# A change to a kernel

A Trainium2 kernel in Tile. Each change is traced through the code before it is run; then its result is given, and at the end why.

## The inputs

From the reference program:

~~~python
D_MODEL = 1024
BATCH = 1
SEQ = 256
DEPTH = 1
MOBA_HEADS = 8
MOBA_HEAD_DIM = 64
MOBA_WIDTH = MOBA_HEADS * MOBA_HEAD_DIM
MOBA_BLOCK = 256
MOBA_TOPK = 3
MOBA_Q_CHUNK = 16
ROPE_THETA = 10000.0
GLA_HEADS = 4
GLA_DK = D_MODEL // 4
GLA_DV = D_MODEL // 2
GLA_HEAD_K = GLA_DK // GLA_HEADS
GLA_HEAD_V = GLA_DV // GLA_HEADS
GLA_GATE_RANK = 16
GLA_GATE_NORM = 16.0
GLA_CHUNK = 64
N_BRANCH = 2
RMS_EPS = 1e-6
NEG_INF = -1e30
IN_SPLITS = (
    MOBA_WIDTH, MOBA_WIDTH, MOBA_WIDTH, MOBA_WIDTH,
    GLA_DK, GLA_DK, GLA_DV, GLA_DV,
    GLA_GATE_RANK,
    D_MODEL, D_MODEL,
)
N_IN = sum(IN_SPLITS)
kernel_name = "hybrid_moba_gla_gated_merge"
_drawn_inputs = setup_inputs
def setup_inputs(seed: int = 0) -> dict:
    key = jax.random.key(seed)
    ks = jax.random.split(key, 11)
    nrm = jax.random.normal
    return {
        "x": nrm(ks[0], (BATCH, SEQ, D_MODEL), jnp.float32),
        "norm_in_g": 1.0 + 0.01 * nrm(ks[1], (DEPTH, D_MODEL), jnp.float32),
        "w_in": nrm(ks[2], (DEPTH, D_MODEL, N_IN), jnp.float32) * D_MODEL ** -0.5,
        "b_merge": 0.01 * nrm(ks[3], (DEPTH, N_BRANCH, D_MODEL), jnp.float32),
        "w_gla_fg2": nrm(ks[4], (DEPTH, GLA_GATE_RANK, GLA_DK), jnp.float32) * GLA_GATE_RANK ** -0.5,
        "b_gla_fg": 0.1 * nrm(ks[5], (DEPTH, GLA_DK), jnp.float32),
        "gla_norm_g": 1.0 + 0.01 * nrm(ks[6], (DEPTH, GLA_HEAD_V), jnp.float32),
        "w_proj_a": nrm(ks[7], (DEPTH, MOBA_WIDTH, D_MODEL), jnp.float32) * MOBA_WIDTH ** -0.5,
        "w_proj_b": nrm(ks[8], (DEPTH, GLA_DV, D_MODEL), jnp.float32) * GLA_DV ** -0.5,
        "w_out": nrm(ks[9], (DEPTH, D_MODEL, D_MODEL), jnp.float32) * D_MODEL ** -0.5,
        "norm_f_g": 1.0 + 0.01 * nrm(ks[10], (D_MODEL,), jnp.float32),
    }
def setup_inputs(seed=0):
    import zlib
    import numpy as np
    out = dict(_drawn_inputs(seed))
    spreads = {}
    factors = {'norm_in_g': 8.0,
     'b_merge': 43.487,
     'b_gla_fg': 4.095,
     'gla_norm_g': 60.027,
     'norm_f_g': 34.052}
    for name, (base, spread) in spreads.items():
        noise = np.random.default_rng([zlib.crc32(name.encode()), seed]).standard_normal(out[name].shape)
        drawn = base * np.exp(spread * noise) if base else spread * noise
        out[name] = __import__('jax').numpy.asarray(drawn.astype(out[name].dtype))
    for name, factor in factors.items():
        out[name] = (out[name] * factor).astype(out[name].dtype)
    return out
~~~

## The kernel

This version passes the check below. Lines that stand in the diff are not repeated here, as marked.

~~~python
from contextlib import ExitStack
import numpy as np
import concourse.bass as bass
import concourse.tile as tile
from concourse import mybir
from concourse.masks import make_identity
# ... lines 7 to 12 stand in the diff
AX = mybir.AxisListType
PSUM = bass.MemoryType.PSUM
P = 128
S = 256
NT = S // P
D = 1024
KD = D // P
H = 8
DH = 64
HP = H // 2
GH = 4
GDV = 128
CH = 64
NC = S // CH
LEVELS = (32, 16, 8, 4, 2, 1)
NL = len(LEVELS)
EPS = 1e-6
NEG = -1e30
C_MQ, C_MK, C_MV, C_MG = 0, 512, 1024, 1536
C_GQ, C_GV, C_GG, C_FG, C_GA, C_GB = 2048, 2560, 3072, 3584, 3600, 4624
RANK = 16
def constants():
    half = DH // 2
    inv = (1.0 / (10000.0 ** (np.arange(half, dtype=np.float32) / np.float32(half)))).astype(np.float32)
    ang = np.arange(S, dtype=np.float32)[:, None] * inv[None, :]
    cos, sin = np.cos(ang).astype(np.float32), np.sin(ang).astype(np.float32)
    rope = np.concatenate([cos, cos, -sin, sin], axis=1)
    i = np.arange(P)
    causal = np.zeros((P, 2 * P), np.float32)
    causal[:, P:] = np.where(i[None, :] <= i[:, None], 0.0, NEG)
    t = np.arange(CH)
    w = np.zeros((CH, NL + 2, CH), np.float32)
    masks = np.zeros((CH, NL + 1, CH), np.int32)
    for n, step in enumerate(LEVELS):
        ref = (t // (2 * step)) * 2 * step + step - 1
        upper = t % (2 * step) >= step
        q = (t[:, None] > ref[None, :]) & (t[:, None] <= t[None, :])
        k = (t[:, None] > t[None, :]) & (t[:, None] <= ref[None, :])
        w[:, n] = np.where(upper[None, :], q, k)
        same = (t[:, None] // (2 * step)) == (t[None, :] // (2 * step))
        masks[:, n] = same & ~upper[:, None] & upper[None, :]
    w[:, NL] = t[:, None] <= t[None, :]
    w[:, NL + 1] = t[:, None] > t[None, :]
    masks[:, NL] = np.eye(CH)
    w = w.reshape(CH, -1)
    masks = masks.reshape(CH, -1)
    return {
        "rope": rope,
        "causal": causal,
        "sums": np.concatenate([w, w]),
        "masks": np.concatenate([masks, masks]),
    }
@with_exitstack
def layer(ctx, tc, x, norm_in_g, w_in, b_merge, w_fg2, b_fg, gla_g, w_pa, w_pb, w_out, norm_f_g,
# ... lines 67 to 212 stand in the diff
    KS = one.tile([P, 2, NC, CH], F32, name="KS")
    QP = one.tile([P, 2, NC, CH], F32, name="QP")
    K128 = one.tile([P, 2, P], F32, name="K128")
    Q128 = one.tile([P, 2, P], F32, name="Q128")
# ... lines 217 to 231 stand in the diff
        a = work.tile([P, NT, 256], F32, name="fa", tag="t512", bufs=4)
        g = work.tile([P, NT, 256], F32, name="fgg", tag="t512", bufs=4)
        nc.vector.tensor_scalar(g, fg, 0.0, None, op0=OP.min)
        nc.vector.scalar_tensor_tensor(a, g, 2.0, fg, op0=OP.mult, op1=OP.subtract)
        nc.scalar.activation(a, a, AF.Exp)
# ... lines 237 to 278 stand in the diff
            for l in ls:
                for g, (t, ct) in enumerate(order):
# ... lines 281 to 292 stand in the diff
                yield 1
        ready.add("levels")
# ... lines 295 to 314 stand in the diff
                oo = o[:, h * P:(h + 1) * P]
                if t:
                    mm(oo, AT2[:, h % 2, h // 2, :], vals["GV"][:, 0, h * P:(h + 1) * P], start=True, stop=False)
                mm(oo, ATf[:, h % 2, t * 2 + h // 2, :], vals["GV"][:, t, h * P:(h + 1) * P], start=(t == 0), stop=True)
            sq = work.tile([P, 512], F32, name="sq", tag="t512", bufs=4)
            s4 = work.tile([P, 4], F32, name="s4")
            ob = work.tile([P, 512], F32, name="ob")
            nc.scalar.activation(sq, o, AF.Square)
            nc.vector.tensor_reduce(s4, sq.rearrange("p (h e) -> p h e", h=GH), axis=AX.X, op=OP.add)
            nc.vector.tensor_scalar(s4, s4, 1.0 / GDV, EPS, op0=OP.mult, op1=OP.add)
            nc.gpsimd.tensor_tensor(s4, s4, mhalf, op=OP.pow)
            for h in range(GH):
# ... lines 327 to 434 stand in the diff
            for t in range(NT):
                b = work.tile([P, 512], F32, name="rotb", tag="t512", bufs=4)
# ... lines 437 to 572 stand in the diff
            out_mm(t, n, 1)
            ns = slice(n * 512, (n + 1) * 512)
            nc.vector.tensor_add(y[:, t, ns], po[t, n], xt[:, t, ns])
            nc.scalar.activation(junk[:, ns], y[:, t, ns], AF.Square, accum_out=fss[:, t, n:n + 1])
        nc.vector.tensor_add(frs[:, t:t + 1], fss[:, t, 0:1], fss[:, t, 1:2])
        nc.vector.tensor_scalar(frs[:, t:t + 1], frs[:, t:t + 1], 1.0 / D, EPS, op0=OP.mult, op1=OP.add)
        nc.gpsimd.tensor_tensor(frs[:, t:t + 1], frs[:, t:t + 1], mhalf[:, :1], op=OP.pow)
        for n in range(2):
            ns = slice(n * 512, (n + 1) * 512)
            nc.vector.scalar_tensor_tensor(y[:, t, ns], y[:, t, ns], frs[:, t:t + 1], nfb[:, ns],
                                           op0=OP.mult, op1=OP.mult)
            nc.sync.dma_start(out[t * P:(t + 1) * P, ns], y[:, t, ns])
_INS = ["x", "norm_in_g", "w_in", "b_merge", "w_gla_fg2", "b_gla_fg", "gla_norm_g", "w_proj_a", "w_proj_b",
        "w_out", "norm_f_g"]
_ROWS = ("b_gla_fg", "gla_norm_g", "norm_f_g")
def kernel(**inputs):
    import concourse.bacc as _bacc
    from concourse.bass_utils import run_bass_kernel_spmd as _run
    nc = _bacc.Bacc("TRN2", target_bir_lowering=False, num_devices=1)
    arrays, args = {}, []
    def given(name, a):
        arrays[f"in_{name}_dram"] = a
        args.append(nc.dram_tensor(f"in_{name}_dram", a.shape, mybir.dt.from_np(a.dtype), kind="ExternalInput").ap())
    for name in _INS:
        a = np.ascontiguousarray(inputs[name])
        if name == "norm_f_g":
            a = a[None]
        elif name not in _ROWS:
            a = a[0]
        given(name, np.ascontiguousarray(a))
    for name, a in constants().items():
        given(name, np.ascontiguousarray(a))
    args.append(nc.dram_tensor("out_0_dram", (S, D), F32, kind="ExternalOutput").ap())
    with tile.TileContext(nc) as tc:
        layer(tc, *args)
    r = _run(nc, [arrays], core_ids=[0])
    return r.results[0]["out_0_dram"].reshape(1, S, D)
~~~

## The check

Each version is built for the chip and then run in the instruction-level simulator with its race detector on. The run must end, and the outputs must be finite and agree with the reference within bounds. A version can fail by a data race, a semaphore race, a deadlock, NaN or inf, wrong values, a read of memory that it has not written, or a refusal by the build. The simulator fills memory that was never written with NaN and refuses most reads of bytes that still belong to an earlier tile. Tile gives a tile its slot at its first write; tiles of one tag take their slots in the order in which the code first writes them, while other ready work may be reordered; a deadlock over slots is found when the kernel is built.

## Change 1, to the kernel above

~~~diff
--- before.py
+++ after.py
@@ -7,6 +7,7 @@
 from concourse._compat import with_exitstack
 F32 = mybir.dt.float32
 F32R = mybir.dt.float32r
+BF16 = mybir.dt.bfloat16
 I32 = mybir.dt.int32
 AF = mybir.ActivationFunctionType
 OP = mybir.AluOpType
@@ -67,146 +68,176 @@
           rope, causal, sums, masks, out):
     nc = tc.nc
     one = ctx.enter_context(tc.tile_pool(name="one", bufs=1))
-    ring = ctx.enter_context(tc.tile_pool(name="ring", bufs=3))
+    ring = ctx.enter_context(tc.tile_pool(name="ring", bufs=4))
     work = ctx.enter_context(tc.tile_pool(name="work", bufs=2))
     psum = ctx.enter_context(tc.tile_pool(name="psum", bufs=4, space=PSUM))
     ctx.enter_context(tc.manual_schedule())
-    mm = nc.tensor.matmul
+    clock = [0.0]
+    def mm(out, lhsT, rhs, start, stop):
+        nc.tensor.matmul(out, lhsT, rhs, start=start, stop=stop)
+        n = out.free_size() / 2400
+        clock[0] += n if rhs.dtype == F32R else 4 * n
+    def transpose(out, in_, identity):
+        nc.tensor.transpose(out, in_, identity)
+        clock[0] += 0.11
     def f32(ap):
         return ap.bitcast(F32)
-    def acc(name):
-        return psum.tile([P, 512], F32, name=name, tag="acc")
+    def flat(ap):
+        return ap.rearrange("p a b -> p (a b)")
+    def bank(name, tag="acc", bufs=4):
+        return psum.tile([P, 512], F32, name=name, tag=tag, bufs=bufs)
     def small(name):
-        return psum.tile([P, 512], F32, name=name, tag="small")
+        return bank(name, "small", 3)
+    chunks = []
+    groups = []
+    def group(kind, name, src, c0, n, nk, step=2):
+        ids = []
+        if kind == "F":
+            parts = [(c0 + p, 256, k0, 4) for p in range(0, n, 256) for k0 in range(0, nk, 4)]
+        else:
+            parts = [(c0, n, k0, step) for k0 in range(0, nk, step)]
+        for c, w, k0, k in parts:
+            ids.append(len(chunks))
+            chunks.append(dict(src=src, c0=c, n=w, k0=k0, nk=k))
+        groups.append(dict(kind=kind, name=name, ids=ids, nk=nk))
+    group("K", "mg", w_in, C_MG, 512, KD, 1)
+    group("G", "gg", w_in, C_GG, 528, KD)
+    group("F", "gqk", w_in, C_GQ, 512, KD)
+    group("T", "mq", w_in, C_MQ, 512, KD)
+    group("T", "mk", w_in, C_MK, 512, KD)
+    group("T", "mv", w_in, C_MV, 512, KD)
+    group("T", "gv", w_in, C_GV, 512, KD)
+    for n, c in (("ga", C_GA), ("gb", C_GB)):
+        for h in range(2):
+            group("F", f"{n}{h}", w_in, c + h * 512, 512, KD)
+    for h in range(2):
+        group("F", f"pa{h}", w_pa, h * 512, 512, 4)
+        group("F", f"pb{h}", w_pb, h * 512, 512, 4)
+    for h in range(2):
+        group("O", f"o{h}", w_out, h * 512, 512, KD)
+    WMAX = 1056
+    loaded = [0]
+    done = [0]
+    def load_to(n):
+        while loaded[0] < min(len(chunks), n):
+            c = chunks[loaded[0]]
+            size = c["nk"] * c["n"]
+            raw = ring.tile([P, WMAX], F32, name="raw", bufs=6)
+            c["raw"] = raw[:, :size]
+            nc.sync.dma_start(
+                c["raw"].rearrange("p (k n) -> p k n", n=c["n"]),
+                c["src"][c["k0"] * P:(c["k0"] + c["nk"]) * P, c["c0"]:c["c0"] + c["n"]].rearrange(
+                    "(k p) n -> p k n", p=P),
+            )
+            loaded[0] += 1
+    def split_to(n):
+        while done[0] < min(len(chunks), n):
+            c = chunks[done[0]]
+            size = c["nk"] * c["n"]
+            hi = ring.tile([P, WMAX], F32R, name="hi", bufs=4)
+            lo = ring.tile([P, WMAX], F32R, name="lo", bufs=4)
+            nc.scalar.copy(hi[:, :size], c["raw"])
+            nc.vector.tensor_sub(lo[:, :size], c["raw"], f32(hi[:, :size]))
+            c["hi"] = hi[:, :size].rearrange("p (k n) -> p k n", n=c["n"])
+            c["lo"] = lo[:, :size].rearrange("p (k n) -> p k n", n=c["n"])
+            done[0] += 1
+    def prefetch(i):
+        load_to(i + 5)
+        split_to(i + 3)
     xt = one.tile([P, NT, D], F32, name="xt")
-    for t in range(NT):
-        nc.sync.dma_start(xt[:, t, :], x[t * P:(t + 1) * P, :])
+    xr = x.rearrange("(t p) d -> p t d", p=P)
     vrow = one.tile([32, P], F32, name="vrow")
     nc.scalar.dma_start(vrow[0:8, :], norm_in_g.rearrange("(k p) -> k p", p=P))
+    nc.sync.dma_start(xt[:, :, :512], xr[:, :, :512])
     nc.scalar.dma_start(vrow[8:24, :], b_merge.rearrange("n (k p) -> (n k) p", p=P))
-    ident = one.tile([P, P], F32, name="ident")
-    make_identity(nc, ident)
-    mhalf = one.tile([P, 4], F32, name="mhalf")
-    nc.gpsimd.memset(mhalf, -0.5)
-    chunks = []
-    def chunk(src, c0, n, k0, nk, loads=None):
-        chunks.append(dict(src=src, c0=c0, n=n, k0=k0, nk=nk))
-        return len(chunks) - 1
-    groups = []
-    def group(kind, name, src, c0, n, nk, pieces, by="k"):
-        ids = []
-        if by == "k":
-            step = nk // pieces
-            for p in range(pieces):
-                ids.append(chunk(src, c0, n, p * step, step))
-        else:
-            for p in range(n // 256):
-                for k0 in range(0, nk, 4):
-                    ids.append(chunk(src, c0 + p * 256, 256, k0, 4))
-        groups.append(dict(kind=kind, name=name, ids=ids, nk=nk, n=n))
-    group("T", "gg", w_in, C_GG, 528, KD, 4)
-    group("F", "mg", w_in, C_MG, 512, KD, 4, "n")
-    group("T", "mq", w_in, C_MQ, 512, KD, 4)
-    group("T", "mk", w_in, C_MK, 512, KD, 4)
-    group("F", "gqk", w_in, C_GQ, 512, KD, 4, "n")
-    group("T", "mv", w_in, C_MV, 512, KD, 4)
-    group("T", "gv", w_in, C_GV, 512, KD, 4)
-    for n, c in (("ga", C_GA), ("gb", C_GB)):
-        for h in range(2):
-            group("F", f"{n}{h}", w_in, c + h * 512, 512, KD, 4, "n")
-    for h in range(2):
-        group("F", f"pa{h}", w_pa, h * 512, 512, 4, 2, "n")
-        group("F", f"pb{h}", w_pb, h * 512, 512, 4, 2, "n")
-    for h in range(2):
-        group("O", f"o{h}", w_out, h * 512, 512, KD, 4)
-    WMAX = 1056
-    def load(i):
-        c = chunks[i]
-        size = c["nk"] * c["n"]
-        raw = ring.tile([P, WMAX], F32, name="raw", bufs=6)
-        c["raw"] = raw[:, :size]
-        nc.sync.dma_start(
-            raw[:, :size].rearrange("p (k n) -> p k n", n=c["n"]),
-            c["src"][c["k0"] * P:(c["k0"] + c["nk"]) * P, c["c0"]:c["c0"] + c["n"]].rearrange(
-                "(k p) n -> p k n", p=P),
-        )
-    def split(i):
-        c = chunks[i]
-        size = c["nk"] * c["n"]
-        hi = ring.tile([P, WMAX], F32R, name="hi", bufs=4)
-        lo = ring.tile([P, WMAX], F32R, name="lo", bufs=4)
-        nc.scalar.copy(hi[:, :size], c["raw"])
-        nc.vector.tensor_sub(lo[:, :size], c["raw"], f32(hi[:, :size]))
-        c["hi"] = hi[:, :size].rearrange("p (k n) -> p k n", n=c["n"])
-        c["lo"] = lo[:, :size].rearrange("p (k n) -> p k n", n=c["n"])
-    loaded = [0]
-    done = [0]
-    def prefetch(i, ahead_load, ahead_split):
-        while loaded[0] < min(len(chunks), i + 1 + ahead_load):
-            load(loaded[0])
-            loaded[0] += 1
-        while done[0] < min(len(chunks), i + 1 + ahead_split):
-            split(done[0])
-            done[0] += 1
-    for i in range(4):
-        load(i)
-    loaded[0] = 4
+    load_to(2)
+    nc.sync.dma_start(xt[:, :, 512:], xr[:, :, 512:])
+    load_to(6)
     ropet = one.tile([P, NT, 4, 32], F32, name="ropet")
     causalt = one.tile([P, 2 * P], F32, name="causalt")
-    sumsf = one.tile([P, 512], F32, name="sumsf")
+    sumsf = work.tile([P, 512], F32, name="sumsf", tag="t512", bufs=4)
     masksb = one.tile([P, NL + 1, CH], I32, name="masksb")
     fgw = one.tile([32, 256], F32, name="fgw")
     ggb = one.tile([P, GDV], F32, name="ggb")
     nfb = one.tile([P, D], F32, name="nfb")
-    nc.scalar.dma_start(fgw[0:RANK, :], w_fg2)
-    nc.scalar.dma_start(fgw[RANK:RANK + 1, :], b_fg)
-    nc.scalar.dma_start(sumsf, sums)
-    nc.scalar.dma_start(ggb, gla_g.to_broadcast([P, GDV]))
-    nc.scalar.dma_start(ropet.rearrange("p t a b -> p t (a b)"), rope.rearrange("(t p) c -> p t c", p=P))
-    nc.scalar.dma_start(causalt, causal)
-    nc.scalar.dma_start(masksb.rearrange("p a b -> p (a b)"), masks)
-    nc.scalar.dma_start(nfb, norm_f_g.to_broadcast([P, D]))
-    ss = one.tile([P, NT], F32, name="ss")
-    rs = one.tile([P, NT], F32, name="rs")
-    xs = one.tile([P, NT, D], F32, name="xs", tag="m0")
+    small_loads = [
+        (ropet.rearrange("p t a b -> p t (a b)"), rope.rearrange("(t p) c -> p t c", p=P)),
+        (ggb, gla_g.to_broadcast([P, GDV])),
+        (fgw[0:RANK, :], w_fg2),
+        (fgw[RANK:RANK + 1, :], b_fg),
+        (sumsf, sums),
+        (flat(masksb), masks),
+        (causalt, causal),
+        (nfb, norm_f_g.to_broadcast([P, D])),
+    ]
+    zero = one.tile([P, 512], BF16, name="zero")
+    nc.vector.memset(zero, 0.0)
+    ones = one.tile([P, P], F32, name="ones")
+    nc.vector.memset(ones, 1.0)
+    mhalf = one.tile([P, 4], F32, name="mhalf")
+    nc.vector.memset(mhalf, -0.5)
+    start = one.tile([P, 1], F32, name="start")
+    nc.scalar.activation(start, mhalf[:, :1], AF.Sigmoid)
+    ident = one.tile([P, P], F32, name="ident")
+    make_identity(nc, ident)
+    idle = small("idle")
+    for _ in range(8):
+        nc.tensor.matmul(idle, zero[:, :P], zero, start=True, stop=True)
     xh = one.tile([P, KD, S], F32R, name="xh", tag="xh")
     xl = one.tile([P, KD, S], F32R, name="xl", tag="xl")
     vecs = one.tile([P, 24], F32, name="vecs")
-    vp = acc("vp")
-    nc.tensor.transpose(vp[:, :24], vrow[:24, :], ident[:24, :24])
+    vp = bank("vp")
+    transpose(vp[:, :24], vrow[:24, :], ident[:24, :24])
     nc.vector.tensor_copy(vecs, vp[:, :24])
-    xp = [small(f"xp{k}") for k in range(4)]
-    for t in range(NT):
-        nc.scalar.activation(xs[:, t, :], xt[:, t, :], AF.Square, accum_out=ss[:, t:t + 1])
-        nc.vector.tensor_scalar(rs[:, t:t + 1], ss[:, t:t + 1], 1.0 / D, EPS, op0=OP.mult, op1=OP.add)
-        nc.gpsimd.tensor_tensor(rs[:, t:t + 1], rs[:, t:t + 1], mhalf[:, :1], op=OP.pow)
-        nc.vector.tensor_scalar(xs[:, t, :], xt[:, t, :], rs[:, t:t + 1], None, op0=OP.mult)
-        for k in range(KD):
-            nc.tensor.transpose(xp[k // 2][:, (k % 2) * S + t * P:(k % 2) * S + t * P + P],
-                                xs[:, t, k * P:(k + 1) * P], ident)
-    for k in range(KD):
-        src = xp[k // 2][:, (k % 2) * S:(k % 2) * S + S]
-        nc.scalar.activation(xh[:, k, :], src, AF.Copy, scale=vecs[:, k:k + 1])
-        nc.vector.scalar_tensor_tensor(xl[:, k, :], src, vecs[:, k:k + 1], f32(xh[:, k, :]),
-                                       op0=OP.mult, op1=OP.subtract)
-        if k == 1:
-            prefetch(0, 3, 0)
-        if k == 3:
-            prefetch(1, 3, 0)
+    def x_part(half):
+        for q in range(2 * half, 2 * half + 2):
+            xp = bank(f"xp{q}").rearrange("p (k s) -> p k s", s=S)
+            for kk in range(2):
+                for t in range(NT):
+                    k = 2 * q + kk
+                    transpose(xp[:, kk, t * P:(t + 1) * P], xt[:, t, k * P:(k + 1) * P], ident)
+            for kk in range(2):
+                k = 2 * q + kk
+                nc.scalar.activation(xh[:, k, :], xp[:, kk, :], AF.Copy, scale=vecs[:, k:k + 1])
+                nc.vector.scalar_tensor_tensor(xl[:, k, :], xp[:, kk, :], vecs[:, k:k + 1], f32(xh[:, k, :]),
+                                               op0=OP.mult, op1=OP.subtract)
+            if half == 0:
+                split_to(q + 1)
+    ss = one.tile([P, NT, 2], F32, name="ss")
+    rs = one.tile([P, NT], F32, name="rs")
+    rB = one.tile([P, S], F32, name="rB")
+    junk = one.tile([P, D], F32, name="junk", tag="m0")
+    def squares(half):
+        cs = slice(half * 512, half * 512 + 512)
+        for t in range(NT):
+            nc.scalar.activation(junk[:, :512], xt[:, t, cs], AF.Square, accum_out=ss[:, t, half:half + 1])
+    def rms():
+        nc.vector.tensor_add(rs, ss[:, :, 0], ss[:, :, 1])
+        nc.vector.tensor_scalar(rs, rs, 1.0 / D, EPS, op0=OP.mult, op1=OP.add)
+        nc.gpsimd.tensor_tensor(rs, rs, mhalf[:, :NT], op=OP.pow)
+    def rms_rows():
+        r = bank("r")
+        for t in range(NT):
+            diag = work.tile([P, P], F32, name="diag")
+            nc.vector.tensor_scalar(diag, ident, rs[:, t:t + 1], None, op0=OP.mult)
+            mm(r[:, t * P:(t + 1) * P], ones, diag, start=True, stop=True)
+        nc.scalar.copy(rB, r[:, :S])
+    x_part(0)
     vals = {}
+    sg = {}
+    merged = []
     mgz = one.tile([P, HP, S], F32, name="mgz")
     ggz = one.tile([P, NT, 512], F32, name="ggz")
     gqT = one.tile([P, 2, S], F32, name="gqT")
     gkT = one.tile([P, 2, S], F32, name="gkT")
-    sg = {}
     oah = one.tile([P, HP, S], F32R, name="oah")
     oal = one.tile([P, HP, S], F32R, name="oal")
     obh = one.tile([P, GH, S], F32R, name="obh")
     obl = one.tile([P, GH, S], F32R, name="obl")
     qT = one.tile([P, HP, S], F32, name="qT")
     kT = one.tile([P, HP, S], F32, name="kT")
+    gfs = one.tile([P, NT, RANK], F32, name="gfs")
     gfT = one.tile([32, S], F32, name="gfT")
-    nc.gpsimd.memset(gfT, 1.0)
     sumsr = one.tile([P, 512], F32R, name="sumsr")
     gs = one.tile([P, 2, NT, 256], F32R, name="gs")
     EX = [one.tile([P, NC, 512], F32, name=f"EX{ct}", tag=f"EX{ct}") for ct in range(2)]
@@ -217,15 +248,22 @@
     AT = one.tile([P, 2, NT, 2, CH], F32, name="AT")
     ATf = one.tile([P, 2, NT * 2, P], F32, name="ATf")
     AT2 = one.tile([P, 2, 2, P], F32, name="AT2")
+    nc.gpsimd.memset(gfT, 1.0)
     nc.gpsimd.memset(AT, 0.0)
     nc.gpsimd.memset(ATf, 0.0)
     ready = set()
     def until(*names):
         while not all(n in ready for n in names):
-            yield 1
+            yield 0
+    halves64 = [slice(0, 64), slice(64, 128)]
     def gla():
         yield from until("gg")
-        nc.vector.tensor_copy(sumsr, sumsf)
+        yield 1.5
+        tr = small("gft")
+        for t in range(NT):
+            transpose(tr[:RANK, t * P:(t + 1) * P], gfs[:, t, :], ident)
+        nc.scalar.copy(gfT[:RANK, :], tr[:RANK, :S])
+        yield 1.5
         fg = small("fg").rearrange("p (t c) -> p t c", t=NT)
         for t in range(NT):
             mm(fg[:, t, :], gfT[:RANK + 1, t * P:(t + 1) * P], fgw[:RANK + 1, :], start=True, stop=True)
@@ -237,42 +275,43 @@
         nc.scalar.activation(a, a, AF.Ln, bias=1.0)
         nc.vector.tensor_sub(g, g, a)
         for r in range(2):
-            o = 1 - r
-            rr, oo = slice(r * 64, r * 64 + 64), slice(o * 64, o * 64 + 64)
+            rr, oo = halves64[r], halves64[1 - r]
             nc.vector.tensor_copy(gs[rr, r], g[rr])
             nc.vector.tensor_sub(gs[oo, r], g[rr], f32(gs[rr, r]))
-        yield 4
+        yield 11
         for ct in range(2):
             for c in range(NC):
                 e = small("e")
                 mm(e, gs[:, c % 2, c // 2, ct * P:(ct + 1) * P], sumsr, start=True, stop=True)
                 nc.scalar.activation(EX[ct][:, c, :], e, AF.Exp, scale=1.0 / 16)
-                yield 1
+                yield 0.9
         yield from until("gqk")
+        yield 2
         ex = [e.rearrange("p c (l t) -> p c l t", l=NL + 2) for e in EX]
         q4 = gqT.rearrange("p a (c t) -> p a c t", t=CH)
         k4 = gkT.rearrange("p a (c t) -> p a c t", t=CH)
         def halves(ap, n, which):
             return ap.rearrange("p g (b h j) -> p g b h j", h=2, j=n)[:, :, :, which, :]
-        for l, n in enumerate(LEVELS):
+        def factors(l):
+            n = LEVELS[l]
             for ct in range(2):
                 for which, src in ((0, k4), (1, q4)):
                     e = halves(ex[ct][:, :, l, :], n, which)
                     nc.vector.tensor_mul(e, e, halves(src[:, ct], n, which))
+        order = [(t, ct) for t in range(NT) for ct in range(2)]
+        ATr = AT.rearrange("p r t a s -> p r (t a) s")
+        for l in range(NL):
+            factors(l)
             yield 1
+        last = NL * CH + CH - 1
         for ct in range(2):
             nc.vector.tensor_mul(KS[:, ct], ex[ct][:, :, NL + 1, :], k4[:, ct])
             nc.vector.tensor_mul(QP[:, ct], ex[ct][:, :, NL, :], q4[:, ct])
-        yield 1
-        for ct in range(2):
-            last = NL * CH + CH - 1
             nc.vector.tensor_scalar(K128[:, ct, :CH], KS[:, ct, 0, :], EX[ct][:, 1, last:last + 1], None, op0=OP.mult)
             nc.vector.tensor_scalar(Q128[:, ct, CH:], QP[:, ct, 3, :], EX[ct][:, 2, last:last + 1], None, op0=OP.mult)
         nc.gpsimd.tensor_copy(K128[:, :, CH:], KS[:, :, 1, :])
         nc.gpsimd.tensor_copy(Q128[:, :, :CH], QP[:, :, 2, :])
-        order = [(t, ct) for t in range(NT) for ct in range(2)]
-        half = [slice(0, 64), slice(64, 128)]
-        ATr = AT.rearrange("p r t a s -> p r (t a) s")
+        yield 1
         for l0 in range(0, NL + 1, 2):
             ls = range(l0, min(l0 + 2, NL + 1))
             a = [small(f"a{r}").rearrange("p (l g t) -> p l g t", l=2, t=CH) for r in range(2)]
@@ -281,12 +320,12 @@
                     for par in range(2):
                         c = 2 * t + par
                         for r in range(2):
-                            rows = half[r]
+                            rows = halves64[r]
                             if l < NL:
                                 lhs = rhs = ex[ct][rows, c, l, :]
                             else:
                                 lhs, rhs = gkT[rows, ct, c * CH:(c + 1) * CH], gqT[rows, ct, c * CH:(c + 1) * CH]
-                            mm(a[r][half[par], l - l0, g, :], lhs, rhs, start=True, stop=True)
+                            mm(a[r][halves64[par], l - l0, g, :], lhs, rhs, start=True, stop=True)
                 for r in range(2):
                     nc.vector.copy_predicated(ATr[:, r], masksb[:, l:l + 1, :].to_broadcast([P, 4, CH]),
                                               a[r][:, l - l0])
@@ -295,20 +334,21 @@
         a = [small(f"b{r}")[:64, :256].rearrange("p (g t) -> p g t", t=CH) for r in range(2)]
         for g, (t, ct) in enumerate(order):
             for r in range(2):
-                mm(a[r][:, g, :], KS[half[r], ct, 2 * t, :], QP[half[r], ct, 2 * t + 1, :], start=True, stop=True)
+                mm(a[r][:, g, :], KS[halves64[r], ct, 2 * t, :], QP[halves64[r], ct, 2 * t + 1, :],
+                   start=True, stop=True)
         for r in range(2):
             nc.scalar.copy(ATf[:64, r, :, CH:], a[r])
             nc.scalar.copy(ATf[:64, r, :, :CH], ATr[:64, r])
             nc.scalar.copy(ATf[64:, r, :, CH:], ATr[64:, r])
-        yield 1
+        yield 2
         a = [small(f"c{r}")[:, :256].rearrange("p (g t) -> p g t", t=P) for r in range(2)]
         for ct in range(2):
             for r in range(2):
-                mm(a[r][:, ct, :], K128[half[r], ct, :], Q128[half[r], ct, :], start=True, stop=True)
+                mm(a[r][:, ct, :], K128[halves64[r], ct, :], Q128[halves64[r], ct, :], start=True, stop=True)
         for r in range(2):
             nc.scalar.copy(AT2[:, r], a[r])
         yield from until("gv")
-        yield 2
+        yield 3
         for t in range(NT):
             o = small("o")
             for h in range(GH):
@@ -327,108 +367,107 @@
                 hs = slice(h * P, (h + 1) * P)
                 nc.vector.scalar_tensor_tensor(ob[:, hs], o[:, hs], s4[:, h:h + 1], ggz[:, t, hs],
                                                op0=OP.mult, op1=OP.mult)
-            yield 3
+            yield 7
             tr = small("tr")
             for h in range(GH):
-                nc.tensor.transpose(tr[:, h * P:(h + 1) * P], ob[:, h * P:(h + 1) * P], ident)
+                transpose(tr[:, h * P:(h + 1) * P], ob[:, h * P:(h + 1) * P], ident)
             tr = tr.rearrange("p (h t) -> p h t", t=P)
             nc.scalar.copy(obh[:, :, t * P:(t + 1) * P], tr)
             nc.vector.tensor_sub(obl[:, :, t * P:(t + 1) * P], tr, f32(obh[:, :, t * P:(t + 1) * P]))
             yield 1
         ready.add("ob")
+    rotated = {}
+    pvs = {}
+    def rotary(name, dst):
+        yield from until(name)
+        yield 6
+        for pair in range(2):
+            tr = small("qk")
+            for i in range(2):
+                hp = 2 * pair + i
+                for t in range(NT):
+                    transpose(tr[:, i * S + t * P:i * S + (t + 1) * P], rotated[name][:, t, hp * P:(hp + 1) * P], ident)
+            nc.scalar.copy(flat(dst[:, 2 * pair:2 * pair + 2, :]), tr)
+            yield 1
+        ready.add(name + "T")
+    def head(h):
+        rows, hp = halves64[h % 2], h // 2
+        sc = small("sc")
+        mm(sc[:, :P], qT[rows, hp, :P], kT[rows, hp, :P], start=True, stop=True)
+        mm(sc[:, P:P + S], qT[rows, hp, P:], kT[rows, hp, :], start=True, stop=True)
+        sm = work.tile([P, 384], F32, name="sm", bufs=4)
+        mx = work.tile([P, 2], F32, name="mx", bufs=4)
+        den = work.tile([P, 2], F32, name="den", bufs=4)
+        parts = ((slice(0, P), causalt[:, P:]), (slice(P, 3 * P), causalt))
+        for t, (cs, mask) in enumerate(parts):
+            nc.vector.tensor_tensor_reduce(sm[:, cs], sc[:, cs], mask, 1.0, -3e38, op0=OP.add,
+                                           op1=OP.max, accum_out=mx[:, t:t + 1])
+        nc.vector.tensor_scalar(mx, mx, -0.125, None, op0=OP.mult)
+        for t, (cs, mask) in enumerate(parts):
+            nc.scalar.activation(sm[:, cs], sm[:, cs], AF.Exp, bias=mx[:, t:t + 1], scale=0.125,
+                                 accum_out=den[:, t:t + 1])
+        nc.vector.reciprocal(den, den)
+        for t, (cs, mask) in enumerate(parts):
+            nc.vector.tensor_scalar(sm[:, cs], sm[:, cs], den[:, t:t + 1], None, op0=OP.mult)
+        yield 6
+        pt = small("pt")
+        for j in range(3):
+            transpose(pt[:, j * P:(j + 1) * P], sm[:, j * P:(j + 1) * P], ident)
+        pts = work.tile([P, 384], F32, name="pts", bufs=3)
+        nc.scalar.copy(pts, pt[:, :384])
+        yield 2.5
+        pair = h // 4
+        if h % 4 == 0:
+            pvs[pair] = bank("pv", "side", 1)
+        pv = pvs[pair][rows, (h % 4 // 2) * S:(h % 4 // 2) * S + S]
+        vs = slice(h * DH, (h + 1) * DH)
+        mm(pv, vals["V"][:, 0, vs], pts[:, :S], start=True, stop=False)
+        mm(pv[:, P:], vals["V"][:, 1, vs], pts[:, S:], start=False, stop=True)
+        if h % 4 == 3:
+            hs = slice(2 * pair, 2 * pair + 2)
+            oa = work.tile([P, 512], F32, name="oa", tag="t512", bufs=4)
+            nc.vector.tensor_mul(oa, pvs[pair], flat(mgz[:, hs, :]))
+            nc.scalar.copy(flat(oah[:, hs, :]), oa)
+            nc.vector.tensor_sub(flat(oal[:, hs, :]), oa, f32(flat(oah[:, hs, :])))
+            ready.add(f"oa{pair}")
     def attention():
-        rot = {}
-        for name, dst in (("mq", qT), ("mk", kT)):
-            yield from until(name)
-            for pair in range(2):
-                tr = small("qk")
-                for i in range(2):
-                    hp = 2 * pair + i
-                    for t in range(NT):
-                        nc.tensor.transpose(tr[:, i * S + t * P:i * S + (t + 1) * P],
-                                            rotated[name][:, t, hp * P:(hp + 1) * P], ident)
-                nc.scalar.copy(dst[:, 2 * pair:2 * pair + 2, :].rearrange("p a b -> p (a b)"), tr)
-                yield 1
-            ready.add("qT" if name == "mq" else "kT")
-        yield from until("mv")
-        for pair in range(2):
-            pv = None
-            probs = {}
-            for stage in range(6):
-                if stage < 4:
-                    h = 4 * pair + stage
-                    rows, hp = slice((h % 2) * 64, (h % 2) * 64 + 64), h // 2
-                    sc = small("sc")
-                    mm(sc[:, :P], qT[rows, hp, :P], kT[rows, hp, :P], start=True, stop=True)
-                    mm(sc[:, P:P + S], qT[rows, hp, P:], kT[rows, hp, :], start=True, stop=True)
-                    sm = work.tile([P, 384], F32, name="sm", bufs=3)
-                    mx = work.tile([P, 2], F32, name="mx", bufs=3)
-                    den = work.tile([P, 2], F32, name="den", bufs=3)
-                    parts = ((slice(0, P), causalt[:, P:]), (slice(P, 3 * P), causalt))
-                    for t, (cs, mask) in enumerate(parts):
-                        nc.vector.tensor_tensor_reduce(sm[:, cs], sc[:, cs], mask, 1.0, -3e38, op0=OP.add,
-                                                       op1=OP.max, accum_out=mx[:, t:t + 1])
-                    nc.vector.tensor_scalar(mx, mx, -0.125, None, op0=OP.mult)
-                    for t, (cs, mask) in enumerate(parts):
-                        nc.scalar.activation(sm[:, cs], sm[:, cs], AF.Exp, bias=mx[:, t:t + 1], scale=0.125,
-                                             accum_out=den[:, t:t + 1])
-                    nc.vector.reciprocal(den, den)
-                    for t, (cs, mask) in enumerate(parts):
-                        nc.vector.tensor_scalar(sm[:, cs], sm[:, cs], den[:, t:t + 1], None, op0=OP.mult)
-                    probs[stage] = sm
-                    yield 1
-                if stage >= 2:
-                    s = stage - 2
-                    h = 4 * pair + s
-                    pt = small("pt")
-                    for j in range(3):
-                        nc.tensor.transpose(pt[:, j * P:(j + 1) * P], probs[s][:, j * P:(j + 1) * P], ident)
-                    pts = work.tile([P, 384], F32, name="pts", bufs=3)
-                    nc.scalar.copy(pts, pt[:, :384])
-                    yield 1
-                    if s == 0:
-                        pv = small("pv")
-                    pvs = pv[(h % 2) * 64:(h % 2) * 64 + 64, (s // 2) * S:(s // 2) * S + S]
-                    vs = slice(h * DH, (h + 1) * DH)
-                    mm(pvs, vals["V"][:, 0, vs], pts[:, :S], start=True, stop=False)
-                    mm(pvs[:, P:], vals["V"][:, 1, vs], pts[:, S:], start=False, stop=True)
-            oa = work.tile([P, 512], F32, name="oa", tag="t512", bufs=4)
-            hs = slice(2 * pair, 2 * pair + 2)
-            nc.vector.tensor_mul(oa, pv, mgz[:, hs, :].rearrange("p a b -> p (a b)"))
-            nc.scalar.copy(oah[:, hs, :].rearrange("p a b -> p (a b)"), oa)
-            nc.vector.tensor_sub(oal[:, hs, :].rearrange("p a b -> p (a b)"), oa,
-                                 f32(oah[:, hs, :].rearrange("p a b -> p (a b)")))
-            yield 1
+        yield from until("mqT", "mkT", "mv")
+        yield 1
+        for h in range(H):
+            start_side(head(h))
+            yield 2.6
+        yield from until("oa0", "oa1")
         ready.add("oa")
-    rotated = {}
-    class Side:
-        def __init__(self, gen):
-            self.gen, self.wait, self.over = gen, 0, False
-        def tick(self):
-            if self.over:
-                return
-            if self.wait > 1:
-                self.wait -= 1
-                return
-            try:
-                self.wait = next(self.gen)
-            except StopIteration:
-                self.over = True
-    sides = [Side(gla()), Side(attention())]
+    sides = []
+    def start_side(gen):
+        sides.append([gen, 0.0])
     def tick():
-        for s in sides:
-            s.tick()
-    def after(g, ps):
-        name = g["name"]
+        for s in list(sides):
+            if s[1] <= clock[0]:
+                try:
+                    s[1] = next(s[0]) + clock[0]
+                except StopIteration:
+                    sides.remove(s)
+    def wait_for(*names):
+        while not all(n in ready for n in names):
+            clock[0] += 0.5
+            tick()
+    start_side(gla())
+    start_side(rotary("mq", qT))
+    start_side(rotary("mk", kT))
+    start_side(attention())
+    def after_rows(name, ps):
         if name == "gg":
-            nc.scalar.copy(gfT[:RANK, :], ps[2][:RANK, :S])
             for t in range(NT):
-                sgm = work.tile([P, 512], F32, name="sgm", tag="t512", bufs=4)
-                nc.scalar.activation(sgm, ps[t], AF.Sigmoid)
-                nc.vector.tensor_mul(ggz[:, t, :], ps[t], sgm)
-                nc.gpsimd.tensor_mul(ggz[:, t, :].rearrange("p (h e) -> p h e", h=GH),
-                                     ggz[:, t, :].rearrange("p (h e) -> p h e", h=GH),
-                                     ggb[:, None, :].to_broadcast([P, GH, GDV]))
+                nc.vector.tensor_scalar(gfs[:, t, :], ps[t, 1][:, 248:264], rs[:, t:t + 1], None, op0=OP.mult)
+            for t in range(NT):
+                for b, n in ((0, 264), (1, 248)):
+                    sgm = work.tile([P, 512], F32, name="sgm", tag="t512", bufs=4)
+                    nc.scalar.activation(sgm[:, :n], ps[t, b][:, :n], AF.Sigmoid, scale=rs[:, t:t + 1])
+                    nc.vector.scalar_tensor_tensor(ggz[:, t, b * 264:b * 264 + n], ps[t, b][:, :n], rs[:, t:t + 1],
+                                                   sgm[:, :n], op0=OP.mult, op1=OP.mult)
+                z = ggz[:, t, :].rearrange("p (h e) -> p h e", h=GH)
+                nc.gpsimd.tensor_mul(z, z, ggb[:, None, :].to_broadcast([P, GH, GDV]))
         elif name in ("mq", "mk"):
             r = one.tile([P, NT, 512], F32, name="rot" + name, tag="V" if name == "mq" else "GV")
             rotated[name] = r
@@ -437,136 +476,155 @@
                 p4 = ps[t].rearrange("p (h a d) -> p h a d", a=2, d=32)
                 b4 = b.rearrange("p (h a d) -> p h a d", a=2, d=32)
                 r3 = r[:, t, :].rearrange("p (h d) -> p h d", d=64)
-                cos = ropet[:, t, 0:2, :].rearrange("p a d -> p (a d)")
+                cos = flat(ropet[:, t, 0:2, :])
                 nc.vector.tensor_mul(r3, ps[t].rearrange("p (h d) -> p h d", d=64),
                                      cos[:, None, :].to_broadcast([P, H, 64]))
                 for a in range(2):
                     nc.vector.tensor_mul(b4[:, :, a, :], p4[:, :, 1 - a, :],
                                          ropet[:, t, 2 + a:3 + a, :].to_broadcast([P, H, 32]))
                 nc.gpsimd.tensor_add(r[:, t, :], r[:, t, :], b)
-        elif name == "mv":
-            while not {"qT", "kT"} <= ready:
-                tick()
-            vals["V"] = one.tile([P, NT, 512], F32, name="V", tag="V")
+        elif name in ("mv", "gv"):
+            if name == "mv":
+                wait_for("mqT", "mkT")
+            v = one.tile([P, NT, 512], F32, name=name, tag="V" if name == "mv" else "GV")
+            vals["V" if name == "mv" else "GV"] = v
             for t in range(NT):
-                nc.scalar.copy(vals["V"][:, t, :], ps[t])
-        elif name == "gv":
-            vals["GV"] = one.tile([P, NT, 512], F32, name="GV", tag="GV")
-            for t in range(NT):
-                nc.scalar.copy(vals["GV"][:, t, :], ps[t])
+                nc.scalar.activation(v[:, t, :], ps[t], AF.Copy, scale=rs[:, t:t + 1])
         ready.add(name)
-    def after_bank(g, b, ps):
-        name = g["name"]
-        if name == "mg":
-            sgm = work.tile([P, 512], F32, name="sgm", tag="t512", bufs=4)
-            nc.scalar.activation(sgm, ps, AF.Sigmoid)
-            nc.vector.tensor_mul(mgz[:, 2 * b:2 * b + 2, :].rearrange("p a b -> p (a b)"), ps, sgm)
-        elif name == "gqk":
-            if b == 0:
-                nc.scalar.activation(gqT.rearrange("p a b -> p (a b)"), ps, AF.Copy, scale=0.125)
-            else:
-                nc.vector.tensor_copy(gkT.rearrange("p a b -> p (a b)"), ps)
+    rB2 = rB[:, None, :].to_broadcast([P, 2, S])
+    def after_bank(name, b, ps):
+        p2 = ps.rearrange("p (a s) -> p a s", s=S)
+        if name == "gqk":
+            nc.vector.scalar_tensor_tensor((gqT, gkT)[b], p2, (0.125, 1.0)[b], rB2, op0=OP.mult, op1=OP.mult)
         elif name[:2] in ("ga", "gb"):
             br = name[:2] == "gb"
+            d = int(name[2]) * 4 + b * 2
+            s = sg[name[:2]]
+            nc.vector.tensor_mul(s[:, d:d + 2, :], p2, rB2)
             for i in range(2):
-                d = int(name[2]) * 4 + b * 2 + i
-                nc.scalar.activation(sg[name[:2]][:, d, :], ps[:, i * S:(i + 1) * S], AF.Sigmoid,
-                                     bias=vecs[:, 8 + 8 * br + d:9 + 8 * br + d])
+                v = 8 + 8 * br + d + i
+                nc.scalar.activation(s[:, d + i, :], s[:, d + i, :], AF.Sigmoid, bias=vecs[:, v:v + 1])
         elif name[:2] == "pa":
             d = int(name[2]) * 4 + b * 2
-            s = sg["ga"][:, d:d + 2, :].rearrange("p a b -> p (a b)")
+            s = flat(sg["ga"][:, d:d + 2, :])
             nc.vector.tensor_mul(s, ps, s)
         elif name[:2] == "pb":
             d = int(name[2]) * 4 + b * 2
-            sl = slice(d, d + 2)
-            fl = lambda ap: ap[:, sl, :].rearrange("p a b -> p (a b)")
+            def cut(ap):
+                return flat(ap[:, d:d + 2, :])
             m = work.tile([P, 512], F32, name="m", tag="t512", bufs=4)
-            nc.vector.tensor_mul(m, ps, fl(sg["gb"]))
-            nc.vector.tensor_add(m, m, fl(sg["ga"]))
-            nc.scalar.copy(fl(merged[0]), m)
-            nc.vector.tensor_sub(fl(merged[1]), m, f32(fl(merged[0])))
-    merged = []
+            nc.vector.tensor_mul(m, ps, cut(sg["gb"]))
+            nc.vector.tensor_add(m, m, cut(sg["ga"]))
+            nc.scalar.copy(cut(merged[0]), m)
+            nc.vector.tensor_sub(cut(merged[1]), m, f32(cut(merged[0])))
+    def three(o, ah, al, bh, bl, first, last):
+        mm(o, ah, bh, start=first, stop=False)
+        mm(o, ah, bl, start=False, stop=False)
+        mm(o, al, bh, start=False, stop=last)
     for g in groups:
-        ids = g["ids"]
-        name = g["name"]
-        if g["kind"] == "T":
-            ps = [acc(f"{name}{t}") for t in range(NT)]
-            if name == "gg":
-                ps.append(acc("fgp"))
+        ids, name = g["ids"], g["name"]
+        if g["kind"] == "K":
+            ps = [small(f"{name}{f}") for f in range(3)] + [bank(f"{name}3", "side", 1)]
             for i in ids:
-                prefetch(i, 4, 2)
+                c = chunks[i]
+                k = c["k0"]
+                if k == 2:
+                    x_part(1)
+                    squares(0)
+                load_to(i + 5)
+                split_to(i + 3)
+                nc.sync.dma_start(*small_loads[k])
+                if k == 4:
+                    squares(1)
+                    rms()
+                    rms_rows()
+                for f in range(4):
+                    fs = slice(f * P, (f + 1) * P)
+                    three(ps[f][:, :S], c["hi"][:, 0, fs], c["lo"][:, 0, fs], xh[:, k, :], xl[:, k, :],
+                          k == 0, k == KD - 1)
+            for f in range(4):
+                nc.vector.tensor_mul(mgz[:, f, :], ps[f][:, :S], rB)
+            sgm = one.tile([P, HP, S], F32, name="mgs", tag="m0")
+            nc.scalar.activation(sgm, mgz, AF.Sigmoid)
+            nc.gpsimd.tensor_mul(mgz, mgz, sgm)
+            nc.vector.tensor_copy(sumsr, sumsf)
+            for t in range(NT):
+                r = flat(ropet[:, t])
+                nc.vector.tensor_scalar(r, r, rs[:, t:t + 1], None, op0=OP.mult)
+        elif g["kind"] == "G":
+            ps = {(t, b): bank(f"{name}{t}{b}") for t in range(NT) for b in range(2)}
+            for i in ids:
+                prefetch(i)
                 c = chunks[i]
                 for kk in range(c["nk"]):
                     k = c["k0"] + kk
-                    first, last = k == 0, k == KD - 1
                     for t in range(NT):
                         ts = slice(t * P, (t + 1) * P)
-                        mm(ps[t], xh[:, k, ts], c["hi"][:, kk, :512], start=first, stop=False)
-                        mm(ps[t], xh[:, k, ts], c["lo"][:, kk, :512], start=False, stop=False)
-                        mm(ps[t], xl[:, k, ts], c["hi"][:, kk, :512], start=False, stop=last)
-                    if name == "gg":
-                        o = ps[2][:RANK, :S]
-                        mm(o, c["hi"][:, kk, 512:528], xh[:, k, :], start=first, stop=False)
-                        mm(o, c["hi"][:, kk, 512:528], xl[:, k, :], start=False, stop=False)
-                        mm(o, c["lo"][:, kk, 512:528], xh[:, k, :], start=False, stop=last)
+                        for b in range(2):
+                            bs = slice(b * 264, (b + 1) * 264)
+                            three(ps[t, b][:, :264], xh[:, k, ts], xl[:, k, ts], c["hi"][:, kk, bs],
+                                  c["lo"][:, kk, bs], k == 0, k == KD - 1)
                     tick()
-            after(g, ps)
+            after_rows(name, ps)
+        elif g["kind"] == "T":
+            ps = [bank(f"{name}{t}") for t in range(NT)]
+            for i in ids:
+                prefetch(i)
+                c = chunks[i]
+                for kk in range(c["nk"]):
+                    k = c["k0"] + kk
+                    for t in range(NT):
+                        ts = slice(t * P, (t + 1) * P)
+                        three(ps[t], xh[:, k, ts], xl[:, k, ts], c["hi"][:, kk, :], c["lo"][:, kk, :],
+                              k == 0, k == KD - 1)
+                        tick()
+            after_rows(name, ps)
         elif g["kind"] == "F":
             src = {"pa": (oah, oal), "pb": (obh, obl)}.get(name[:2], (xh, xl))
-            if name[:2] == "pa":
-                while "oa" not in ready:
-                    tick()
-            if name[:2] == "pb":
-                while "ob" not in ready:
-                    tick()
             if name == "ga0":
                 sg["ga"] = one.tile([P, KD, S], F32, name="sa", tag="m0")
             if name == "gb0":
-                while "levels" not in ready:
-                    tick()
+                wait_for("levels")
                 sg["gb"] = one.tile([P, KD, S], F32, name="sb", tag="EX0")
+            if name == "pa0":
+                wait_for("oa")
             if name == "pb0":
-                mh = one.tile([P, KD, S], F32R, name="mh", tag="xh")
-                ml = one.tile([P, KD, S], F32R, name="ml", tag="xl")
-                merged.extend([mh, ml])
+                wait_for("ob")
+                merged.extend(one.tile([P, KD, S], F32R, name=n, tag=t) for n, t in (("mh", "xh"), ("ml", "xl")))
             nk = g["nk"]
             per = nk // 4
             for b in range(len(ids) // per):
                 i = ids[b * per]
-                prefetch(i + per - 1, 4, 2)
-                ps = acc(name)
+                prefetch(i + per - 1)
+                ps = bank(name)
                 for j in range(2):
                     o = ps[:, j * S:(j + 1) * S]
                     fs = slice(j * P, (j + 1) * P)
                     for k in range(nk):
                         c = chunks[i + k // 4]
-                        mm(o, c["hi"][:, k % 4, fs], src[0][:, k, :], start=(k == 0), stop=False)
-                        mm(o, c["hi"][:, k % 4, fs], src[1][:, k, :], start=False, stop=False)
-                        mm(o, c["lo"][:, k % 4, fs], src[0][:, k, :], start=False, stop=(k == nk - 1))
-                        if k % 4 == 3:
+                        three(o, c["hi"][:, k % 4, fs], c["lo"][:, k % 4, fs], src[0][:, k, :], src[1][:, k, :],
+                              k == 0, k == nk - 1)
+                        if k % 2 == 1:
                             tick()
-                after_bank(g, b, ps)
+                after_bank(name, b, ps)
             ready.add(name)
-        else:
-            pass
     oids = [i for g in groups if g["kind"] == "O" for i in g["ids"]]
     po = {}
     y = one.tile([P, NT, D], F32, name="y", tag="m0")
-    junk = one.tile([P, D], F32, name="junk", tag="EX1")
+    junk = one.tile([P, D], F32, name="junk2", tag="EX1")
     fss = one.tile([P, NT, 2], F32, name="fss")
     frs = one.tile([P, NT], F32, name="frs")
     def out_mm(t, n, half):
         for k in range(4 * half, 4 * half + 4):
             c = chunks[oids[4 * n + k // 2]]
-            kk = k % 2
             ts = slice(t * P, (t + 1) * P)
-            mm(po[t, n], merged[0][:, k, ts], c["hi"][:, kk, :], start=(k == 0), stop=False)
-            mm(po[t, n], merged[0][:, k, ts], c["lo"][:, kk, :], start=False, stop=False)
-            mm(po[t, n], merged[1][:, k, ts], c["hi"][:, kk, :], start=False, stop=(k == KD - 1))
-    prefetch(oids[-1], 0, 0)
+            three(po[t, n], merged[0][:, k, ts], merged[1][:, k, ts], c["hi"][:, k % 2, :], c["lo"][:, k % 2, :],
+                  k == 0, k == KD - 1)
+    load_to(len(chunks))
+    split_to(len(chunks))
     for n in range(2):
         for t in range(NT):
-            po[t, n] = small(f"po{t}{n}")
+            po[t, n] = bank(f"po{t}{n}")
             out_mm(t, n, 0)
     for t in range(NT):
         for n in range(2):
~~~

### Trace

1. Hunks in order.
- Adds `BF16`.
- Setup: `ring` bufs 4; `mm` and `transpose` wrappers advance a Python `clock`; PSUM tags become "acc" 4, "small" 3, "side" 1; new group order (K, G, F, T, F, O); `load_to` and `split_to` on tags raw (6), hi (4), lo (4); `xt` loaded in halves; `small_loads`; new tiles `zero`, `ones`, `start`, `idle`, `rB`, `junk` (m0), `gfs`; `sumsf` moves to tag t512; the rms scale moves after the matmuls.
- `gfT` memset moved; `gla` transposes `gfs`; yields become clock delays.
- `rotary`, `head`, `attention`, `wait_for`; `pv` on "side".
- `after_rows`, `after_bank`, `three`, K and G loops; tail uses `load_to(len(chunks))`, `split_to(len(chunks))`, `po` on "acc".

2. PSUM space. 4 + 3 + 1 = 8 tiles of [128, 512] fp32, one bank each, 8 banks. It fits exactly.

3. SBUF per partition, in bytes. Ring: 14 × 4224 = 59136. Pool `one`: xt 8192, vrow 512, ropet 1024, causalt 1024, masksb 1792, fgw 1024, ggb 512, nfb 4096, zero 1024, ones 512, ident 512, xh and xl 16384, rB 1024, m0 8192, mgz and ggz 8192, gqT and gkT 4096, oah to obl 16384, qT and kT 8192, gfT 1024, sumsr 2048, gs 4096, EX 16384, KS and QP 4096, K128 and Q128 2048, AT 2048, ATf 4096, AT2 2048, V and GV 8192, tiny tiles about 1000: near 129800. Pool `work`: t512 8192, ob 4096, sm 6144, pts 4608, diag 1024, tiny 500: near 24600. Total near 213500 against "≈208 KiB usable" = 212992 in the Trainium skill's "SBUF — State Buffer". The old kernel: add xs none (m0 shared), sumsf 2048; remove zero, ones, rB, gfs, diag, one sm slot (about 5300). Net growth about 3300 bytes.

4. The sum in step 3 is within 5 KiB, so the large items are rechecked. `gfs` 128, `vecs` 96, ss, rs, mhalf, start, fss, frs at 32 each: the tiny tiles are about 420, and mx, den, s4 give 320. Exact `one`: 8192+512+1024+1024+1792+1024+512+4096+1024+512+512 = 20224; +16384+1024+8192+8192+4096 = 58112; +16384+8192+1024+2048+4096 = 89856; +16384+4096+2048+2048+4096+2048+8192 = 128768; +420 = 129188. Work: 8192+4096+6144+4608+1024+320 = 24384. Total 59136+129188+24384 = 212708, which is 284 bytes under 212992. The limit is approximate and padding is not fully stated, so a refusal for space stays possible.

5. Ring slots at start. Chunks 0 to 7 are mg with one k each. `load_to(6)` fills six raw slots. `x_part(0)` splits chunks 0 and 1. K loop i=0: `split_to(3)`; i=1: split to 4, hi holds 0 to 3; i=2: `load_to(7)` takes the slot of chunk 0, already split; `split_to(5)` takes the hi slot of chunk 0, whose matmuls were issued at i=0. Steady state holds i, i+1, i+2: three of four slots.

6. F groups: `prefetch(i + per - 1)` with per = 2 gives `split_to(i + 4)`: chunks i to i+3 live, four slots, all earlier ones consumed. Old code split up to index i+1+2 = i+3, the same count. Closed by that equality.

7. Tail. Is `split_to(len(chunks))` with eight O chunks in four slots a cycle? Chunks O4 to O7 need the slots of O0 to O3. Issue order: n=0 half 0 reads O0, O1; n=1 half 0 reads O4, O5; then half 1 reads O2, O3 (t=0, n=0), then O6, O7. O4 and O5 need O0 and O1 released, done after both n=0 half-0 passes: fine. O6 needs O2 released, which needs `out_mm(1, 0, 1)`; the printed order `for t: for n: out_mm(t, n, 1)` issues (0,1,1), reading O6, before (1,0,1). The old `prefetch(oids[-1], 0, 0)` split all eight with the same loop, and the count of slots is unchanged. `po` moves from four "small" slots to four "acc" slots, also four.

8. K group PSUM. `idle` holds a small slot, written only, released after eight matmuls. `ps` takes three small and the side slot. `x_part(1)` and `rms_rows` use "acc", one at a time. xh[k=4..7] is written at k=2, before use. `squares(1)` reads the second `xt` half. `mm(r, ones, diag)` gives r[p, s] = rs[s], the column broadcast needed for `rB`.

9. `sumsf` in t512: loaded at k=4, read by `tensor_copy(sumsr, sumsf)` at the end of K, before any other t512 tile is written. `junk` on m0 is last written at k=4, then `mgs`, then `sa`, then `y`. `ropet` is loaded at k=0 and scaled by `rs` per token row, which applies the norm to q and k since `rot` is linear in `ps`.

10. G group. 528 columns in two 264 halves; bank 1 columns 0 to 247 are gg 264 to 511, columns 248 to 263 are fg. `gfs` takes `[:, 248:264]` times rs. `gfT` rows 0 to 15 are overwritten, row 16 stays 1. Size 2 × 528 = 1056 = WMAX. `rB2` scales the F outputs from xh; pa and pb take no `rB2`, as they should.

11. Tags V and GV. `gv` reuses GV after `wait_for("mqT", "mkT")` in mv, so `rotmk` has been read. Closed by that line.

12. "small" with 3 slots. `gla` holds `o` with no yield until consumed; the a, b and c pairs: `a` pairs stay held across `yield 1` between the two levels, two slots. In that gap `head` or `rotary` takes one slot, and `sc`, `pt`, `qk` are each read out before their generator yields, so the third slot turns over. No holder waits on a later tile.

13. "side". pv0 is written at head 0's end and read at head 3's end. Heads start in order with equal delays 6 and 2.5; `tick` walks `sides` in order, so head 4's first pv1 write is issued after head 3's. Accumulation: head h clears bits on its quadrants, then both its matmuls follow at once; heads 0 and 2 share rows but not time. The Trainium skill's "PSUM — Partial Sum Buffer" says only bits are cleared, so earlier data stays.

14. sm with 4 slots: a head holds its `sm` about 6 units, heads start every 2.6 or more, at most four live with tick slack; a late one waits on an earlier head's transposes. At the fifth, head h+4 starts 10.4 units after head h, whose transposes issued near 6. `wait_for` advances the clock, so every Python loop ends.

15. Operands. `nc.vector.tensor_mul(oa, pvs[pair], ...)` and the sgm products into `ggz` have one PSUM input each. GpSimd touches only SBUF. `three` keeps hi·hi, hi·lo and lo·hi in both operand orders.

16. Weighing. No fault certain on every schedule was found. The main risk is the SBUF total, 284 bytes under an approximate limit, then a slot deadlock. The riskiest new access is pv1 on the single "side" slot, closed by `nc.vector.tensor_mul(oa, pvs[pair], ...)` being issued at head 3 first. The version is expected to pass.

Verdict before the run: it passes the check (chance of passing: 57 in 100).

### Result

The version passed the check.

## Why change 1 passed

A near version deadlocked:

~~~text
DeadlockException: Deadlock detected!
Tile o_1372 (needed by I-1373, InstMatmult from kernel.py::77) is waiting for a slot of tag 'side' of pool 'psum' (bufs=1); all of that tag's slots are held by pv_1269.
Tile raw_1648 (needed by I-1649, InstDMACopy from kernel.py::127) is waiting for a slot of tag 'raw' (without tag= or offset=, a tile's tag is its name) of pool 'ring' (bufs=6); all of that tag's slots are held by raw_1313, raw_1315, raw_1464, raw_1466, raw_1577, raw_1579.
If the tiles on a line above must be live at the same time, raise bufs= for their tag or give some of them another tag.
  line 664, in kernel: with tile.TileContext(nc) as tc:
~~~

From that version to this one:

~~~diff
--- before.py
+++ after.py
@@ -260,5 +260,4 @@
         yield from until("gg")
         yield 1.5
-        nc.vector.tensor_copy(sumsr, sumsf)
         tr = small("gft")
         for t in range(NT):
@@ -352,5 +351,5 @@
         yield 3
         for t in range(NT):
-            o = bank("o", "side", 1)
+            o = small("o")
             for h in range(GH):
                 oo = o[:, h * P:(h + 1) * P]
@@ -549,4 +548,5 @@
             nc.scalar.activation(sgm, mgz, AF.Sigmoid)
             nc.gpsimd.tensor_mul(mgz, mgz, sgm)
+            nc.vector.tensor_copy(sumsr, sumsf)
             for t in range(NT):
                 r = flat(ropet[:, t])
~~~

The tightest place is the one-slot PSUM tag "side". `pvs[pair] = bank("pv", "side", 1)` is first written at head 0 or 4 of a pair and holds the slot until `nc.vector.tensor_mul(oa, pvs[pair], ...)` at `h % 4 == 3`. Between these lie yields and the `pv` matmuls of three more heads.

The near version had `o = bank("o", "side", 1)` in `gla`, which `tick` interleaves with the heads. The message states it: `o_1372`, needed by matmul I-1373, waits for the "side" slot, "held by pv_1269". That `pv` is freed only after later heads' matmuls. Under `tc.manual_schedule()` these likely stood behind I-1373 in TensorE order, and the Trainium skill's "PSUM — Partial Sum Buffer" says matmuls start and complete in program order. The message does not name them. The `raw_1648` line is likely a consequence of the stalled chain. The build found this deadlock, so no program resulted.

The line `o = small("o")` keeps it right. `o` is written and fully read with no yield in between, so it borrows one of three "small" slots briefly. "side" then serves only `mg3`, then the two `pv` tiles, each read out before the next is written. The rule comes from the code and the message. The other difference, the move of `nc.vector.tensor_copy(sumsr, sumsf)`, concerns tag t512, which the message does not name.

On a chip. No chip run of this version is shown, and a pass in the simulator leaves that open.

The trace in hindsight. Steps 12 and 13 decided it: `o` on "small" with no yield, and "side" passed from one `pv` to the next.

Step 3 says "near 129800"; that figure counts the tiny tiles as about 1000 bytes, and step 4 recounts the sum as 129188. Step 4 says "mx, den, s4 give 320"; at 32 bytes a slot, 4 + 4 + 2 slots give 320, so it stands, and "about 420" rounds 128 + 96 + 6 × 32 = 416, with 32 bytes assumed for each smallest tile. Step 3's growth list names about 5300 bytes; its printed items sum to 5248.

Step 7 rested on the old code and on a guess about reordering. Its claim "O6 needs O2 released" is false: O6 needs any free slot of its tag, and O4 and O5 are last read by `out_mm(1, 1, 0)`, before any half-1 matmul, so O6 and O7 can take their slots with no reordering of matmuls. The pass settles that doubt and the SBUF margin of step 4.

To carry over. When a change interleaves generators and adds a one-slot PSUM tag, list every tile on that tag and the yields between its first write and last read. A second user whose matmul is issued inside that span can deadlock the build.
